# A change to a kernel

A Trainium2 kernel in raw Bass. Each change is traced through the code before it is run; then its result is given, and at the end why.

## The inputs

From the reference program:

~~~python
D_MODEL = 1024
BATCH = 1
SEQ = 256
DEPTH = 2
N_MIXERS = 4
RMS_EPS = 1e-6
D_FF = ((8 * D_MODEL // 3 + 255) // 256) * 256
DA_HEAD_DIM = 64
DA_HEADS = D_MODEL // (2 * DA_HEAD_DIM)
DA_QBLOCK = 128
RT_HEADS = 4
RT_KEY_DIM = D_MODEL // RT_HEADS
RT_VAL_DIM = 2 * RT_KEY_DIM
RT_CHUNK = 128
SG_WIDTH = 3 * D_MODEL
SG_GROUPS = 8
SG_CHUNK = 128
LRU_WIDTH = ((4 * D_MODEL // 3 + 255) // 256) * 256
LRU_BLOCK = 128
LRU_BLOCKS = LRU_WIDTH // LRU_BLOCK
CONV_WIDTH = 4
RG_C = 8.0
DEPTH_2 = 1
CHUNK = 64
N_PAST_CHUNKS = 8
BAND = (N_PAST_CHUNKS + 1) * CHUNK
ATT_HEADS = 8
ATT_HEAD_DIM = 64
ATT_WIDTH = ATT_HEADS * ATT_HEAD_DIM
MAX_REL = 256
N_REL = 2 * MAX_REL + 1
DN_HEADS = 4
DN_HEAD_DIM = 128
DN_WIDTH = DN_HEADS * DN_HEAD_DIM
CONV_K = 4
D_FF_2 = 4 * D_MODEL
EPS = 1e-6
SPLITS = [ATT_WIDTH, 2 * ATT_WIDTH, 3 * ATT_WIDTH,
          3 * ATT_WIDTH + 3 * DN_WIDTH,
          3 * ATT_WIDTH + 4 * DN_WIDTH,
          3 * ATT_WIDTH + 4 * DN_WIDTH + DN_HEADS]
def setup_inputs(seed=0):
    out = dict(first_inputs(seed))
    for name, value in second_inputs(seed + 1).items():
        if name != "x":
            out[name + "_2"] = value
    return out
def setup_inputs(seed=0):
    import zlib
    import numpy as np
    out = dict(_drawn_inputs(seed))
    spreads = {}
    factors = {'ffn1_norm': 2.981,
     'ffn2_norm': 4.856,
     'da_q_gain': 2.907,
     'da_k_gain': 2.851,
     'da_subln': 3.195,
     'rt_subln': 32.218,
     'att_q_gain_2': 3.797,
     'att_k_gain_2': 3.771,
     'att_out_gain_2': 21.867,
     'dn_out_gain_2': 32.512,
     'rel_bias_2': 7.787,
     'dn_a_log_2': 5.125,
     'ffn_norm_gain_2': 8.0}
    for name, (base, spread) in spreads.items():
        noise = np.random.default_rng([zlib.crc32(name.encode()), seed]).standard_normal(out[name].shape)
        drawn = base * np.exp(spread * noise) if base else spread * noise
        out[name] = __import__('jax').numpy.asarray(drawn.astype(out[name].dtype))
    for name, factor in factors.items():
        out[name] = (out[name] * factor).astype(out[name].dtype)
    return out
~~~

## The kernel

This version passes the check below. Parts that the changes do not touch are left out, as marked.

~~~python
from contextlib import ExitStack
import numpy as np
import concourse.bass as bass
from concourse import mybir
ALU = mybir.AluOpType
ACT = mybir.ActivationFunctionType
AX_X = mybir.AxisListType.X
F32 = mybir.dt.float32
F32R = mybir.dt.float32r
P = 128
T = 256
D = 1024
KD = D // P
EPS = 1e-6
RING = 3
BLOCK = 2048
FF = 2816
FFC = FF // 256
# ... lines 19 to 22 left out
CHUNK = 64
# ... lines 24 to 26 left out
LEVELS = 6
MASKED = -1e30
C_IDENT = 0
C_CUM = C_IDENT + P
C_LAST = C_CUM + P
C_OWN_IDENT = C_LAST + P
C_OWN_CUM = C_OWN_IDENT + CHUNK
C_LEVEL = C_OWN_CUM + CHUNK
C_END = C_LEVEL + LEVELS * CHUNK
def constants():
    j = np.arange(P)[:, None]
# ... lines 38 to 45 stand in the diff
    for n in range(LEVELS):
        half = 1 << n
        table[:, C_LEVEL + n * CHUNK:C_LEVEL + (n + 1) * CHUNK] = (
# ... lines 49 to 53 left out
    decay = np.where(dist[:, None, :] >= 0, gamma[None, :, None] ** np.maximum(dist, 0)[:, None, :], 0.0)
# ... lines 55 to 59 left out
def first_then_second_block(nc, A, out):
    ctx = ExitStack()
    with ctx:
        def sb(name, shape, dt=F32):
            return ctx.enter_context(nc.sbuf_tensor(name, shape, dt))
        def sem(name):
            return ctx.enter_context(nc.semaphore(name))
# ... lines 67 to 70 left out
        xg = sb("xg", [P, 2, D])
# ... lines 72 to 74 left out
        with nc.sbuf_tensor("relu", [P, 2, 512], F32) as relu:
# ... lines 76 to 78 left out
        square = hid[:, :, :].rearrange("p t n -> p (t n)")
# ... lines 80 to 83 left out
        table = sb("table", [P, C_END])
        room = sb("room", [P, 2 * 6144])
        rstd_row = room[:, 2 * 6144 - T:2 * 6144]
        qT = sb("qT", [P, 8, T])
        kT = sb("kT", [P, 8, T])
        bias = sb("bias", [P, 8, T])
# ... lines 90 to 113 left out
        da_proj, at = carve(0, 2, 3072)
        prob, at = carve(at, 2, 2, 384)
        prob1, at = carve(at, 384)
        mixed, at = carve(at, 2, 384)
        mixT, at = carve(at, 384)
        head_out, at = carve(at, 2, P)
        da_lam, at = carve(at, 4, DA_DH)
        lam_prod, at = carve(at, 2, DA_DH)
        subln, at = carve(at, P)
        rt_q, at = carve(0, 2, D)
        rt_k, at = carve(at, 2, D)
        rt_v, at = carve(at, 2, RT_H * RT_DV)
        rt_g, at = carve(at, 2, RT_H * RT_DV)
# ... lines 127 to 136 left out
        mx_dn, at = carve(0, 3, 2, 512)
        mx_gate, at = carve(at, 2, 512)
        mx_att, at = carve(at, 3, 2, 512)
        free = at
        conv_in, at = carve(at, 12, CONV_K - 1 + T)
        conv_v, at = carve(at, 4, T)
        conv_out = [qT[:, 4:8, :], kT[:, 4:8, :], conv_v]
        dn_qhT, dn_khT = qT[:, 4:8, :], kT[:, 4:8, :]
        prob_a = [carve(at, 384)[0], carve(at + 384, 384)[0], carve(free + 1536, 384)[0]]
# ... lines 146 to 148 left out
        def by_pair(ap):
            return ap.rearrange("p (u n) -> p u n", u=8)
        def flat(ap):
            return ap.rearrange("p a b -> p (a b)")
# ... lines 153 to 171 stand in the diff
        dn_gain = late[:, 640:768]
        gain_rows = late[0:64, 0:P]
        conv_w = sb("conv_w", [P, CONV_K * 12])
        a_log = sb("a_log", [P, DN_H])
        dt_bias = sb("dt_bias", [P, DN_H])
        att_gain = sb("att_gain", [P, 2])
        tail_w = sb("tail_w", [P, KD, 8])
# ... lines 179 to 185 stand in the diff
        ea = sb("ea", [P, DN_H])
        att_max = sb("att_max", [P, 8, 2])
        att_sum = sb("att_sum", [P, 2, 8])
        att_recip = sb("att_recip", [P, 2, 8])
        bank = [ctx.enter_context(nc.psum_tensor(f"bank{i}", [P, 512], F32)) for i in range(8)]
        ident = table[:, C_IDENT:C_IDENT + P]
# ... lines 192 to 269 left out
        mx_exprow = sem("mx_exprow")
# ... lines 271 to 275 left out
        mx_zero = sem("mx_zero")
# ... lines 277 to 284 left out
        mx_ktail = sem("mx_ktail")
        mx_back_psum = sem("mx_back_psum")
        mx_back = sem("mx_back")
        mx_gram = sem("mx_gram")
        mx_attT = sem("mx_attT")
# ... lines 290 to 292 left out
        mx_MT = sem("mx_MT")
        mx_Y = sem("mx_Y")
        mx_Ysb = sem("mx_Ysb")
        mx_Z = sem("mx_Z")
        mx_inv = sem("mx_inv")
# ... lines 298 to 303 stand in the diff
        mx_O = sem("mx_O")
        mx_SU = sem("mx_SU")
        mx_state = sem("mx_state")
# ... lines 307 to 366 left out
        def quarter(ap, b):
            return ap[:, 4 * b:4 * b + 4, :]
        def wide(ap):
            return ap.unsqueeze(2).to_broadcast([P, ap.shape[1], P])
# ... lines 371 to 374 left out
        def _(sp):
            def claim(n, turns):
                sp.wait_ge(lo_ready, n + 1 + RING * turns)
            def load_in_pair(n, w, j, c, turns=0):
                claim(n, turns)
                rows = w.rearrange("(j k p) n -> j p k n", k=4, p=P)[j]
                dst = raw[:, n % RING, :].rearrange("p (k h n) -> p k h n", k=4, h=2)
# ... lines 382 to 384 left out
            def load_in(n, w, j, col, turns=0):
                claim(n, turns)
                rows = w.rearrange("(j k p) n -> j p k n", k=4, p=P)[j]
                dst = raw[:, n % RING, :].rearrange("p (k n) -> p k n", k=4)
# ... lines 389 to 396 left out
            def load_first_half(kh):
                rows = ffn_weights[0][0].rearrange("(j k p) n -> j p k n", k=4, p=P)[0]
                dst = raw[:, 0, :].rearrange("p (k h n) -> p k h n", k=4, h=2)
# ... lines 400 to 476 left out
        def _(act):
# ... lines 478 to 521 left out
            def ffn(f, n0):
                cb = FFC * f
                def silu(c, i=0, at=4):
                    for b in range(4):
# ... lines 526 to 533 left out
                        else:
                            dst = (relu, relu, hid)[b][:, 0, b % 2 * T:b % 2 * T + T]
# ... lines 536 to 594 left out
            def read_chunk(n0, m0, m, dst, func=ACT.Copy, pair=None):
                for t in range(2):
# ... lines 597 to 602 left out
                    src = bank[(m % 3 if pair is None else pair) * 2 + t]
                    act.activation(dst[:, t, :], src[:, :], func, scale=rstd[:, t:t + 1])\
                        .then_inc(proj_read, 1)
            def da():
                n0, n1 = first["da_in"], first["da_out"]
                def read(m):
                    read_chunk(n0, 0, m, da_proj[:, :, da_cols[m]:da_cols[m] + 512], pair=da_pair[m])
# ... lines 610 to 615 left out
                def turned_q(c):
                    act.wait_ge(qk_turned, 2 * c + 1)
                    act.activation(qT[:, 2 * c:2 * c + 2, :].rearrange("p h n -> p (h n)"), bank[(6, 0, 0, 2)[c]][:, :], ACT.Copy,
                                   scale=da_gain[:, 0:1]).then_inc(qT_ready, 1)
                def exponentials(i, m):
# ... lines 621 to 623 left out
                    for b in range(2):
                        cols = slice(0, P) if b == 0 else slice(P, 384)
                        act.activation(prob[:, i % 2, m, cols], bank[6 + m][:, cols], ACT.Exp,
                                       bias=neg_max[:, i % 2, 2 * m + b:2 * m + b + 1],
# ... lines 628 to 698 left out
            def rt():
                n0, n1 = first["rt_in"], first["rt_out"]
                def turned_y(h):
                    dst, _, at = rt_yT[h]
# ... lines 703 to 739 left out
            def mix():
# ... lines 741 to 753 left out
                def silu(s):
                    act.wait_ge(mx_conv, 12 * s + 12)
                    act.activation(flat(conv_out[s]), flat(conv_out[s]), ACT.Silu).then_inc(mx_silu, 1)
# ... lines 757 to 761 left out
                def squares(s):
# ... lines 763 to 765 left out
                    act.activation(flat(sq8), flat(dn_tok[s]), ACT.Square).then_inc(mx_dnsq, 1)
                def probabilities(i):
                    act.wait_ge(mx_max, 2 * i + 2)
                    for b in range(2):
                        cols = slice(0, P) if b == 0 else slice(P, 384)
                        act.activation(prob_a[i % 3][:, cols], prob_a[i % 3][:, cols], ACT.Exp, scale=-1.0,
                                       bias=att_max[:, i, b:b + 1], accum_out=att_sum[:, b, i:i + 1])\
                                           .then_inc(mx_P, 1)
                def turned_probabilities(h):
# ... lines 775 to 777 left out
                    act.activation(probT, bank[2][:, 0:384], ACT.Copy).then_inc(mx_PT, 1)
# ... lines 779 to 793 left out
                dst = [mx_dn[:, m, :, :] for m in range(3)] + [mx_att[:, m, :, :] for m in range(3)] + [mx_gate]
                def read(m):
                    read_chunk(n0, 18, m, dst[m], ACT.Silu if m == 6 else ACT.Copy, mx_pair[m])
                for m in range(3):
# ... lines 798 to 800 left out
                    if m == 0:
                        act.wait_ge(mx_small, MX_SMALL)
                        act.activation(tail_hi[:, :, :], tail_w[:, :, :], ACT.Copy).then_inc(mx_tail_hi, 1)
                    read(m)
                act.wait_ge(mx_tail, 1)
                act.activation(tail_row, bank[6][0:8, 0:T], ACT.Copy).then_inc(mx_tail_sb, 1)
# ... lines 807 to 812 left out
                act.activation(conv_w[:, :], bank[7][:, 0:48], ACT.Copy).then_inc(mx_convw, 1)
                act.wait_ge(mx_zero, 1)
# ... lines 815 to 818 left out
                act.activation(ez, uu, ACT.Exp, scale=-1.0).then_inc(mx_exp, 1)
                act.activation(dd.rearrange("p (t h) -> p t h", t=2), tail_ab[:, :, 4:8], ACT.Exp, scale=-1.0)\
                    .then_inc(mx_exp, 1)
                act.activation(ea[:, :], a_log[:, :], ACT.Exp).then_inc(mx_exp, 1)
                act.wait_ge(mx_onep, 1)
                act.activation(ln, uu, ACT.Ln).then_inc(mx_ln, 1)
# ... lines 825 to 832 left out
                read(4)
# ... lines 834 to 836 left out
                act.wait_ge(mx_dec, 1)
                act.activation(edec, dec, ACT.Exp).then_inc(mx_etail, 1)
                act.wait_ge(mx_last_diff, 1)
# ... lines 840 to 851 stand in the diff
                squares(1)
                read(6)
                for c in range(2):
                    act.wait_ge(mx_aT_psum, 2 * c + 1)
                    act.activation(flat(qT[:, 2 * c:2 * c + 2, :]), bank[2 - 2 * c][:, :], ACT.Copy, scale=att_gain[:, 0:1])\
                        .then_inc(mx_aq, 1)
                for s in range(2):
                    for t in range(2):
                        act.wait_ge(mx_back_psum, 2 * s + t + 1)
                        act.activation((dn_qhT, dn_khT)[s][:, :, t * P:t * P + P], by_four(bank[4 + s * 2 + t][:, :]),
                                       ACT.Copy).then_inc(mx_back, 1)
                probabilities(0)
                turned_probabilities(0)
                probabilities(1)
                for n in range(1, LEVELS):
                    act.wait_ge(mx_Y, n)
# ... lines 868 to 893 stand in the diff
                split(n1 + 4)
                split(n1 + 5)
            act.sem_inc(proj_read, 6)
# ... lines 897 to 905 left out
            act.dma_start(table[:, P:], A["c_table"][:, P:]).then_inc(table_full, 16)
# ... lines 907 to 923 left out
        def _(pool):
# ... lines 925 to 939 left out
            def da():
# ... lines 941 to 947 left out
                pool.tensor_copy(diag_bias, bias[:, :, 0:P]).then_inc(bias_full, 1)
                pool.wait_ge(bias_full, 17)
                def q_squares(half):
# ... lines 951 to 953 left out
                    for t in range(2):
                        q = da_proj[:, t, half * 512:half * 512 + 512]
                        pool.tensor_tensor(xg[:, t, 0:512], q, q, ALU.mult).then_inc(qk_square, 1)
# ... lines 957 to 995 left out
            def mix():
# ... lines 997 to 1001 left out
                pool.memset(bias[0:CHUNK, :, 0:CHUNK], MASKED).then_inc(mx_bias, 1)
                pool.wait_ge(mx_bias, 17)
                def att_squares(s):
# ... lines 1005 to 1013 left out
                    pool.tensor_tensor(att_rs[:, at], att_ss[:, at], neghalf[:, 0:16], ALU.pow).then_inc(qk_rnorm, 1)
                att_squares(0)
                att_squares(1)
                for s in range(2):
                    pool.wait_ge(mx_dnss, s + 1)
                    link(pool.tensor_scalar(dn_ss[:, s, :], dn_ss[:, s, :], EPS, None, ALU.add))
                    ins = pool.tensor_tensor(dn_rstd[:, s, :], dn_ss[:, s, :], neghalf[:, 0:8], ALU.pow)
                    if s == 0:
                        link(ins)
# ... lines 1023 to 1035 stand in the diff
                pool.wait_ge(mx_MT, 4)
                for t in range(2):
                    pool.tensor_tensor(by_four(mx_gate[:, t, :]), by_four(mx_gate[:, t, :]),
                                       dn_gain[:, :].unsqueeze(1).to_broadcast([P, 4, P]), ALU.mult)\
                                           .then_inc(mx_gate_gain, 1)
                pool.wait_ge(mx_aoss, 2)
                link(pool.tensor_scalar(meansq[:, :], head_ss[:, :], 1.0 / 512, EPS, ALU.mult, ALU.add))
# ... lines 1043 to 1045 left out
                pool.tensor_tensor(dn_rstd[:, 0, :], dn_ss[:, 0, :], neghalf[:, 0:8], ALU.pow).then_inc(mx_or, 1)
# ... lines 1047 to 1056 left out
        def _(dve):
# ... lines 1058 to 1066 left out
            def split(n, turns=0):
                dve.wait_ge(hi_ready, n + 1 + RING * turns)
                dve.tensor_tensor(w_lo[:, n % RING, :], raw[:, n % RING, :], w_hi[:, n % RING, :].bitcast(F32),
                                  ALU.subtract).then_inc(lo_ready, 1)
# ... lines 1071 to 1114 left out
            def norm(g, scale=None, n=None):
                def lo(half):
                    for k in range(4 * half, 4 * half + 4):
                        dve.wait_ge(xt_hi_ready, 8 * g + k + 1)
                        dve.scalar_tensor_tensor(xT_lo[:, k, :], turned_x(k), gain_of(g, k), xT_hi[:, k, :].bitcast(F32),
                                                 ALU.mult, ALU.subtract).then_inc(xt_lo_ready, 1)
# ... lines 1121 to 1150 left out
            def ffn(f, n0):
# ... lines 1152 to 1183 left out
                last = FFC - 2
# ... lines 1185 to 1190 left out
            def da():
# ... lines 1192 to 1210 left out
                def mix_maps(h):
# ... lines 1212 to 1216 left out
                    for b in range(2):
                        cols = slice(0, P) if b == 0 else slice(P, 384)
                        last = dve.tensor_scalar(prob1[:, cols], prob[:, h % 2, 1, cols], recip_lam[:, b:b + 1],
# ... lines 1220 to 1238 left out
                def maxima(i):
                    for m in range(2):
                        dve.wait_ge(scores_ready, 2 * i + m + 1)
                        if i >= 2 and m == 0:
                            dve.wait_ge(da_exp, 4 * (i - 1))
                        for b in range(2):
                            cols = slice(0, P) if b == 0 else slice(P, 384)
                            dve.tensor_reduce(neg_max[:, i % 2, 2 * m + b:2 * m + b + 1], bank[6 + m][:, cols],
                                              AX_X, ALU.max, negate=True).then_inc(da_max, 1)
# ... lines 1248 to 1352 left out
            def mix():
# ... lines 1354 to 1356 left out
                def log_decay():
                    dve.wait_ge(mx_exp, 3)
                    dve.tensor_scalar(uu, ez, 1.0, None, ALU.add).then_inc(mx_onep, 1)
                    link(dve.tensor_scalar(beta, dd, 1.0, None, ALU.add))
                    dve.reciprocal(beta, beta).then_inc(mx_beta, 1)
# ... lines 1362 to 1375 left out
                def convolve(s):
                    dve.wait_ge(mx_conv_in, s + 1)
                    dve.wait_ge(mx_conv_in2, s + 1)
                    for j in range(1, CONV_K):
                        for k in range(4):
# ... lines 1381 to 1385 left out
                            dst = conv_out[s][:, k, :]
                            dve.scalar_tensor_tensor(dst, conv_in[:, c, j:j + T], conv_w[:, 12 * j + c:12 * j + c + 1],
                                                     dst, ALU.mult, ALU.add).then_inc(mx_conv, 1)
                def att_sum_squares(u):
                    dve.wait_ge(qk_square, 8 + u + 1)
                    dve.tensor_reduce(att_ss[:, 8 * u:8 * u + 8], att_square.rearrange("p (g d) -> p g d", d=AT_DH),
                                      AX_X, ALU.add).then_inc(qk_sumsq, 1)
# ... lines 1393 to 1399 left out
                def sum_squares(s):
                    dve.wait_ge(mx_dnsq, s + 1)
                    dve.tensor_reduce(dn_ss[:, s, :], sq8, AX_X, ALU.add).then_inc(mx_dnss, 1)
                def level_mask(n):
                    if n > 2:
                        dve.wait_ge(mx_Y, n - 2)
                    dve.tensor_tensor(dn_MT[n % 2], dn_AT, level[n], ALU.mult).then_inc(mx_MT, 1)
                def maxima(i):
                    dve.wait_ge(mx_S, i + 1)
                    if i >= 3:
                        dve.wait_ge(mx_PT_psum, i - 2)
                    for b in range(2):
                        cols, first_key = ((slice(0, P), P - 1), (slice(P, 384), T - 1))[b]
                        biased_maximum(prob_a[i % 3][:, cols], bank[i % 2][:, cols], bias[:, i, first_key::-1],
                                       att_max[:, i, b:b + 1]).then_inc(mx_max, 1)
                def att_out(g):
# ... lines 1416 to 1418 left out
                    for t in range(2):
                        dve.tensor_tensor(att_y[:, t, g * 256:g * 256 + 256].rearrange("p (g d) -> p g d", d=AT_DH),
# ... lines 1421 to 1452 stand in the diff
                    split(n0 + 2 + u)
                    if u == 1:
                        dve.wait_ge(mx_tail_hi, 1)
                        dve.tensor_tensor(tail_lo[:, :, :], tail_w[:, :, :], tail_hi[:, :, :].bitcast(F32), ALU.subtract)\
                            .then_inc(mx_tail_lo, 1)
                dve.wait_ge(mx_ab, 2)
                link(dve.tensor_tensor(by_t(zz), tail_ab[:, :, 0:4], each_t(dt_bias[:, :]), ALU.add))
                dve.scalar_tensor_tensor(uu, zz, -1.0, zz, ALU.mult, ALU.max).then_inc(mx_abs, 1)
# ... lines 1461 to 1470 left out
                dve.tensor_copy(dec, bank[6][:, 16:24]).then_inc(mx_dec, 1)
                convolve(1)
# ... lines 1473 to 1478 stand in the diff
                    for r in halves:
                        last = dve.tensor_tensor(quarter(dn_LT, b)[r], by_four(bank[4 + b][:, :])[r, :, r],
                                                 dec[r, 4 * b:4 * b + 4].unsqueeze(2).to_broadcast([CHUNK, 4, CHUNK]),
                                                 ALU.subtract)
                link(last)
                dve.tensor_scalar(flat(dn_LT), flat(dn_LT), 0.0, None, ALU.min).then_inc(mx_diff, 1)
# ... lines 1485 to 1488 left out
                dve.wait_ge(mx_etail, 2)
                link(dve.tensor_tensor(bed, beta, edec, ALU.mult))
# ... lines 1491 to 1497 stand in the diff
                dve.tensor_tensor(flat(dn_AT), flat(dn_LT), bank[2][:, :], ALU.mult).then_inc(mx_masked, 1)
                sum_squares(0)
                att_normalise(0)
                att_normalise(1)
                for t in range(2):
                    dve.wait_ge(mx_tok_psum, 4 + t + 1)
                    dve.tensor_tensor(quarter(dn_vbeta, t), by_four(bank[4 + t][:, :]), wide(beta[:, 4 * t:4 * t + 4]), ALU.mult)\
                        .then_inc(mx_vbeta, 1)
                sum_squares(1)
                for s in range(2):
                    dve.wait_ge(mx_dnr, s + 1)
                    dve.wait_ge(mx_tok, 4)
                    dve.tensor_tensor(dn_tok[s], dn_tok[s], wide(dn_rstd[:, s, :]), ALU.mult).then_inc(mx_dnn, 1)
# ... lines 1511 to 1517 left out
                dve.wait_ge(mx_gram, 1)
                link(dve.tensor_tensor(flat(dn_AT), flat(dn_AT), bank[4][:, :], ALU.mult))
                dve.tensor_tensor(dn_X, dn_AT, level[0], ALU.mult).then_inc(mx_N0, 1)
                dve.wait_ge(mx_N0, 1)
                link(dve.tensor_tensor(dn_XT, own_idents, dn_X, ALU.subtract))
                level_mask(1)
                dve.wait_ge(mx_N0T, 1)
# ... lines 1525 to 1531 stand in the diff
                    if n == 4:
# ... lines 1533 to 1566 stand in the diff
                        at = (slice(None), slice(4 * p, 4 * p + 4), slice(t * P, t * P + P))
                        dve.tensor_tensor(xT_lo[at], by_four(bank[b + t][:, :]), xT_hi[at].bitcast(F32), ALU.subtract)\
                            .then_inc(yT_lo, 1)
                turned_output(0, 0)
                for t in range(2):
                    dve.wait_ge(mx_osq, t + 1)
                    dve.tensor_reduce(dn_ss[:, 0, 4 * t:4 * t + 4], by_four(square[:, t * 512:t * 512 + 512]), AX_X,
                                      ALU.add).then_inc(mx_oss, 1)
# ... lines 1575 to 1601 left out
        def _(pe):
# ... lines 1603 to 1619 left out
            def in_block(n, j, banks, turns=0, norm=None, done=None):
                wait_block(n, turns)
                hi, lo = by_four(w_hi[:, n % RING, :]), by_four(w_lo[:, n % RING, :])
                for t in range(2):
                    if norm is not None and j == 0 and t == 1:
                        turn(norm, 1)
                    tok = slice(t * P, t * P + P)
# ... lines 1627 to 1634 left out
            def out_block(n, lhs, k0, start, stop, turns=0, norm=None, accs=range(4)):
# ... lines 1636 to 1638 left out
                for q in accs:
                    if q == 3 and norm is not None:
                        turn(norm, 0)
                    tok = slice(q % 2 * P, q % 2 * P + P)
# ... lines 1643 to 1766 left out
            def da():
                n0 = first["da_in"]
                both = ident_r.unsqueeze(1).to_broadcast([P, 2, P])
                def out_part(h, q):
# ... lines 1771 to 1778 left out
                    tok = slice(q % 2 * P, q % 2 * P + P)
# ... lines 1780 to 1785 left out
                def half_block(u, t):
# ... lines 1787 to 1795 left out
                    tok = slice(t * P, t * P + P)
# ... lines 1797 to 1966 left out
            def mix():
# ... lines 1968 to 2000 left out
                def to_tokens(s):
                    pe.wait_ge(mx_silu, s + 1)
                    for t in range(2):
                        for h in range(4):
                            tr = pe.transpose(bank[4 + s % 2 * 2 + t][:, h * P:h * P + P],
                                              conv_out[s][:, h, t * P:t * P + P], ident)
                        tr.then_inc(mx_tok_psum, 1)
# ... lines 2008 to 2031 left out
                def values_2(h):
# ... lines 2033 to 2035 left out
                    v = mx_att[:, 2, :, h * AT_DH:h * AT_DH + AT_DH]
                    o = [bank[3][:, h % 4 * P + t * AT_DH:h % 4 * P + (t + 1) * AT_DH] for t in range(2)]
# ... lines 2038 to 2074 stand in the diff
                            tr = pe.transpose(bank[b + t][:, k * P:k * P + P], src[:, t, k * P:k * P + P], ident)
                        tr.then_inc(yT_psum, 1)
                for m in range(7):
                    for j in range(2):
# ... lines 2079 to 2095 left out
                        elif m == 4:
                            pe.wait_ge(mx_g, 1)
                            pe.wait_ge(table_full, 32)
                            pe.matmul(bank[6][:, 16:24], cum, gg, start=True, stop=True).then_inc(mx_cum, 1)
                        elif m == 5 and j == 0:
                            pe.wait_ge(mx_dec, 1)
                            pe.matmul(bank[6][:, 24:32], last_row, dec, start=True, stop=True).then_inc(mx_last, 1)
                            pe.wait_ge(mx_conv_in, 3)
# ... lines 2104 to 2115 stand in the diff
                            to_tokens(2)
                        if j == 0 and m > 3:
                            pe.wait_ge(proj_read, 6 + 2 * (18 + m))
# ... lines 2119 to 2136 left out
                for b, rhs in ((4, dn_khT), (7, dn_qhT)):
                    for u in range(8):
                        for r in halves:
                            tok = slice(u // 4 * P + r.start, u // 4 * P + r.stop)
                            mm = pe.matmul(bank[b][r, u * CHUNK:u * CHUNK + CHUNK], dn_khT[:, u % 4, tok],
                                           rhs[:, u % 4, tok], start=True, stop=True)
                    mm.then_inc(mx_gram, 1)
# ... lines 2144 to 2150 left out
                for n in range(1, LEVELS):
                    pe.wait_ge(mx_MT, n)
                    if n == 1:
                        pe.wait_ge(mx_inv0, 1)
                    else:
                        pe.wait_ge(mx_inv, 2 * n - 3)
                    by_chunk(bank[4], dn_MT[n % 2], dn_X).then_inc(mx_Y, 1)
# ... lines 2158 to 2194 stand in the diff
                pe.wait_ge(mx_y, 4)
                turn_output(1, dn_y, 6)
                out_block(n1 + 1, (xT_hi, xT_lo), 2, False, False, accs=(1, 2, 3))
# ... lines 2198 to 2239 left out
~~~

## The check

Each version is built for the chip and then run in the instruction-level simulator with its race detector on. The run must end, and the outputs must be finite and agree with the reference within bounds. A version can fail by a data race, a semaphore race, a deadlock, NaN or inf, wrong values, a read of memory that it has not written, or a refusal by the build. The simulator fills memory that was never written with NaN and refuses most reads of bytes that still belong to an earlier tile. The race detector takes semaphore waits and drains, with what follows from them, as order. Queue order serves between TensorE's matmuls and transposes, except in the row-tile case below; on another engine it does not order a compute instruction's write after an earlier compute instruction's read, whatever the distance. It also counts as data races, when nothing orders them, two engines on one PSUM bank and 32-partition quadrant, reads included; two matmuls from different row tiles of one tiling mode into one bank and quadrant; and two Pool instructions in which different Q7 cores both read or both write the same 16 partitions, the cores being counted from each operand's start partition. A wait on an engine's compute instruction covers its earlier compute instructions. Most reads of SBUF or PSUM bytes last written under another tensor's name are refused, padding included.

## Change 1, to the kernel above

~~~diff
--- before.py
+++ after.py
@@ -38,8 +38,8 @@
     i = np.arange(P)[None, :]
     table = np.zeros((P, C_END), np.float32)
     table[:, C_IDENT:C_IDENT + P] = i == j
-    table[:, C_CUM:C_CUM + P] = (j <= i) & (j // CHUNK == i // CHUNK)
-    table[:, C_LAST:C_LAST + P] = j == (i // CHUNK) * CHUNK + CHUNK - 1
+    table[:, C_CUM:C_CUM + P] = j <= i
+    table[:, C_LAST:C_LAST + P] = j == P - 1
     jc, ic = j % CHUNK, i[:, :CHUNK]
     table[:, C_OWN_IDENT:C_OWN_IDENT + CHUNK] = ic == jc
     table[:, C_OWN_CUM:C_OWN_CUM + CHUNK] = jc <= ic
@@ -153,19 +153,24 @@
         dn_tok = [by_pair(room[:, s * 1024:s * 1024 + 1024]) for s in range(3)]
         dn_kbe, dn_ktail, dn_vbeta = dn_tok
         dn_AT = by_pair(room[:, free:free + 512])
-        dn_attT = by_pair(room[:, free + 1024:free + 1536])
+        dn_attT = by_pair(room[:, 5120:6144])
         dn_X = by_pair(room[:, free + 2048:free + 2560])
         dn_XT = by_pair(flat(conv_v)[:, 0:512])
         dn_LT = by_pair(xg[:, 0, 0:512])
         dn_exprow = by_pair(xg[:, 1, :])
-        dn_Y = by_pair(flat(dn_khT)[:, 0:512])
-        dn_val = by_pair(room[:, free:free + 1024])
-        dn_kcT = [by_pair(room[:, free + 2048 + c * 512:free + 2560 + c * 512]) for c in range(2)]
-        dn_state, dn_vnew = [xg[:, 0, 0:512], flat(kT[:, 4:6, :])], xg[:, 0, 512:1024]
+        dn_Y = by_pair(room[:, free + 512:free + 1024])
+        halves = [slice(0, CHUNK), slice(CHUNK, P)]
+        first_half, second_half = halves
+        dn_cross_LT = by_pair(xg[first_half, 0, 512:1024])
+        dn_cross_AT = by_pair(flat(conv_v)[first_half, 512:1024])
+        dn_XT_whole = by_pair(flat(dn_khT))
+        dn_val = room[:, free:free + 512]
+        dn_kcT = room[:, free + 2560:free + 3072].rearrange("p (h n) -> p h n", h=4)
+        dn_state = xg[:, 0, 0:512]
+        dn_vnew = [square[:, 0:512], room[:, free + 2048:free + 2560]]
         dn_y = room[:, 0:1024].rearrange("p (t n) -> p t n", t=2)
         sq8 = by_pair(square)
         dn_MT = [by_pair(square[:, 0:512]), by_pair(square[:, 512:1024])]
-        halves = [slice(0, CHUNK), slice(CHUNK, P)]
         att_y = mx_att[:, 0, :, :]
         out_gain = late[:, 0:512]
         conv_row = late[0:CONV_K * 12, 512:640]
@@ -179,7 +184,7 @@
         tail_hi = sb("tail_hi", [P, KD, 8], F32R)
         tail_lo = sb("tail_lo", [P, KD, 8], F32R)
         small = sb("small", [P, 24, 8])
-        (ab, zz, ez, uu, ln, dd, gg, beta, dec, etail, edec, bed, dn_ss, dn_rstd, att_ss, att_rs) = (
+        (neg_dec, zz, ez, uu, ln, dd, gg, beta, dec, etail, edec, bed, dn_ss, dn_rstd, att_ss, att_rs) = (
             [small[:, n, :] for n in range(12)] + [small[:, n:n + 2, :] for n in (12, 14)]
             + [small[:, n:n + 4, :].rearrange("p a b -> p (a b)") for n in (16, 20)])
         tail_ab = sb("tail_ab", [P, 2, 8])
@@ -298,6 +303,11 @@
         mx_val = sem("mx_val")
         mx_valsb = sem("mx_valsb")
         mx_kc = sem("mx_kc")
+        mx_cross_LT = sem("mx_cross_LT")
+        mx_cross_AT = sem("mx_cross_AT")
+        mx_cross_att = sem("mx_cross_att")
+        mx_cross_Y = sem("mx_cross_Y")
+        mx_cross_X = sem("mx_cross_X")
         mx_qd = sem("mx_qd")
         mx_KS = sem("mx_KS")
         mx_vnew = sem("mx_vnew")
@@ -840,12 +850,16 @@
                 act.activation(etail, etail, ACT.Exp).then_inc(mx_etail, 1)
                 act.wait_ge(mx_rows, 1)
                 act.wait_ge(mx_diff, 1)
-                for b in range(2):
-                    act.activation(flat(quarter(dn_exprow, b)), bank[4 + b][:, :], ACT.Exp).then_inc(mx_exprow, 1)
+                act.activation(flat(quarter(dn_exprow, 1)), bank[5][:, :], ACT.Exp).then_inc(mx_exprow, 1)
                 act.activation(flat(dn_LT), flat(dn_LT), ACT.Exp).then_inc(mx_exprow, 1)
                 split(n0 + 13)
+                for u in range(8):
+                    at = u % 4 * P + CHUNK
+                    cross = act.activation(dn_cross_LT[:, u, :], bank[4 + u // 4][first_half, at:at + CHUNK], ACT.Exp,
+                                           bias=neg_dec[first_half, u:u + 1])
+                cross.then_inc(mx_cross_LT, 1)
+                read(5)
                 tokens(0)
-                read(5)
                 silu(2)
                 squares(0)
                 tokens(1)
@@ -868,26 +882,27 @@
                     act.activation(flat(dn_Y), bank[4][:, :], ACT.Copy).then_inc(mx_Ysb, 1)
                     if n <= 3:
                         split(n1 + n - 1)
+                    if n + 1 == LEVELS:
+                        probabilities(6)
                     turned_probabilities(n)
-                    probabilities(n + 1)
-                probabilities(7)
-                act.wait_ge(mx_val, 1)
-                for b in (1, 0):
-                    if b == 0:
-                        act.wait_ge(mx_vnew, 1)
-                    act.activation(flat(quarter(dn_val, b)), bank[4 + b][:, :], ACT.Copy).then_inc(mx_valsb, 1)
+                    probabilities(n + 1 if n + 1 < LEVELS else 7)
                 turned_probabilities(6)
+                act.wait_ge(mx_Z, 2 * LEVELS - 1)
+                act.activation(dn_XT_whole[first_half, :, second_half], by_pair(bank[5][first_half, :]), ACT.Copy,
+                               scale=-1.0).then_inc(mx_cross_X, 1)
                 turned_probabilities(7)
+                act.wait_ge(mx_val, 2)
+                act.activation(dn_val, bank[5][:, :], ACT.Copy).then_inc(mx_valsb, 1)
                 act.wait_ge(mx_ao, 4)
                 for t in range(2):
                     act.activation(relu[:, 0, :], att_y[:, t, :], ACT.Square, accum_out=head_ss[:, t:t + 1])\
                         .then_inc(mx_aoss, 1)
                     act.wait_ge(mx_aoss, t + 1)
-                act.wait_ge(mx_O, 2)
+                act.wait_ge(mx_O, 1)
                 act.wait_ge(mx_dnss, 2)
                 act.activation(square[:, 0:512], bank[4][:, :], ACT.Square).then_inc(mx_osq, 1)
                 turned_output(0, 0)
-                act.wait_ge(mx_O, 4)
+                act.wait_ge(mx_O, 2)
                 act.activation(square[:, 512:1024], bank[5][:, :], ACT.Square).then_inc(mx_osq, 1)
                 turned_output(1, 6)
                 split(n1 + 3)
@@ -1023,13 +1038,16 @@
                         ins = pool.tensor_scalar(dn_rstd[:, 0, :], dn_rstd[:, 0, :], DN_D ** -0.5, None, ALU.mult)
                     ins.then_inc(mx_dnr, 1)
                 pool.wait_ge(mx_back_psum, 4)
-                pool.tensor_tensor(dn_kbe, dn_tok[1], wide(bed), ALU.mult).then_inc(mx_ktail, 1)
-                pool.wait_ge(mx_ktail, 1)
-                pool.tensor_tensor(dn_ktail, dn_tok[1], wide(etail), ALU.mult).then_inc(mx_ktail, 1)
-                pool.wait_ge(mx_MT, 2)
-                pool.tensor_tensor(dn_qhT[:, :, 0:P], dn_qhT[:, :, 0:P], quarter(dn_exprow, 0), ALU.mult)\
+                pool.tensor_tensor(quarter(dn_kbe, 1), quarter(dn_tok[1], 1), wide(bed[:, 4:8]), ALU.mult)\
                     .then_inc(mx_ktail, 1)
-                pool.wait_ge(mx_MT, 3)
+                pool.tensor_tensor(quarter(dn_ktail, 0), quarter(dn_tok[1], 0), wide(etail[:, 0:4]), ALU.mult)\
+                    .then_inc(mx_ktail, 1)
+                pool.wait_ge(mx_ktail, 2)
+                pool.memset(dn_attT[second_half, :, first_half], 0.0).then_inc(mx_zero, 1)
+                pool.wait_ge(mx_zero, 2)
+                pool.wait_ge(mx_gram, 4)
+                pool.memset(dn_XT_whole[second_half, :, first_half], 0.0).then_inc(mx_zero, 1)
+                pool.wait_ge(mx_zero, 3)
                 pool.tensor_tensor(dn_qhT[:, :, P:T], dn_qhT[:, :, P:T], quarter(dn_exprow, 1), ALU.mult)\
                     .then_inc(mx_qd, 1)
                 pool.wait_ge(proj_read, 6 + 2 * 25)
@@ -1421,32 +1439,6 @@
                                           bank[3][:, :].rearrange("p (h t d) -> p t h d", h=4, t=2)[:, t],
                                           att_recip[:, t, 4 * g:4 * g + 4].unsqueeze(2).to_broadcast([P, 4, AT_DH]),
                                           ALU.mult).then_inc(mx_ao, 1)
-                def new_values(n):
-                    t, r = n // 2, slice(n % 2 * CHUNK, n % 2 * CHUNK + CHUNK)
-                    if n == 0:
-                        dve.wait_ge(mx_val, 1)
-                        dve.tensor_copy(dn_vnew[r, :], bank[4][r, :]).then_inc(mx_vnew, 1)
-                    else:
-                        if n == 1:
-                            dve.wait_ge(mx_valsb, 2)
-                        dve.wait_ge(mx_KS, n)
-                        if n >= 2:
-                            dve.wait_ge(mx_O, n - 1)
-                        dve.tensor_tensor(dn_vnew[r, :], flat(quarter(dn_val, t))[r, :], bank[6][r, :], ALU.subtract)\
-                            .then_inc(mx_vnew, 1)
-                def new_state(n):
-                    t, last = n // 2, n % 2 * CHUNK + CHUNK - 1
-                    dve.wait_ge(mx_SU, n + 1)
-                    if n == 0:
-                        dve.tensor_copy(dn_state[0], bank[7][:, :]).then_inc(mx_state, 1)
-                    else:
-                        dve.wait_ge(mx_O, n)
-                        for h in range(4):
-                            at = slice(h * P, h * P + P)
-                            dve.wait_ge(mx_state, 4 * (n - 1) + 1)
-                            decay = dn_exprow[:, 4 * t + h, last:last + 1]
-                            dve.scalar_tensor_tensor(dn_state[n % 2][:, at], dn_state[(n - 1) % 2][:, at], decay, bank[7][:, at],
-                                                     ALU.mult, ALU.add).then_inc(mx_state, 1)
                 norm(6, None, n0 + 1)
                 dve.memset(conv_in[:, :, 0:3], 0.0).then_inc(mx_zero, 1)
                 for u in range(6):
@@ -1473,6 +1465,7 @@
                 att_sum_squares(0)
                 dve.wait_ge(mx_dec, 1)
                 dve.wait_ge(mx_last, 1)
+                dve.tensor_scalar(neg_dec, dec, -1.0, None, ALU.mult)
                 dve.tensor_tensor(etail, bank[6][:, 24:32], dec, ALU.subtract).then_inc(mx_last_diff, 1)
                 dve.wait_ge(mx_rows, 1)
                 for b in range(2):
@@ -1491,7 +1484,7 @@
                 att_sum_squares(2)
                 att_sum_squares(3)
                 dve.wait_ge(table_full, 32)
-                dve.wait_ge(mx_exprow, 3)
+                dve.wait_ge(mx_exprow, 2)
                 link(dve.tensor_tensor(dn_LT, dn_LT, sum_mask, ALU.mult))
                 dve.wait_ge(mx_rows, 2)
                 dve.wait_ge(mx_conv, 36)
@@ -1525,7 +1518,9 @@
                 dve.tensor_tensor(dn_X, own_idents, by_pair(bank[5][:, :]), ALU.subtract).then_inc(mx_inv0, 1)
                 maxima(1)
                 dve.wait_ge(mx_gram, 2)
-                dve.tensor_tensor(flat(dn_attT), flat(dn_LT), bank[7][:, :], ALU.mult).then_inc(mx_attT, 1)
+                for r in halves:
+                    own = dve.tensor_tensor(dn_attT[r, :, r], dn_LT[r], by_pair(bank[7][r, :]), ALU.mult)
+                own.then_inc(mx_attT, 1)
                 for n in range(1, LEVELS):
                     if n + 1 < LEVELS:
                         level_mask(n + 1)
@@ -1533,34 +1528,52 @@
                         att_out(0)
                     elif n > 1:
                         split(n1 + min(n - 2, 2))
-                    for z, (dst, src) in enumerate(((dn_X, bank[5]), (dn_XT, bank[6]))):
-                        if z or n + 1 < LEVELS:
-                            dve.wait_ge(mx_Z, min(2 * n - 1 + z, 2 * LEVELS - 3))
+                    if n + 1 < LEVELS:
+                        for z, (dst, src) in enumerate(((dn_X, bank[5]), (dn_XT, bank[6]))):
+                            dve.wait_ge(mx_Z, 2 * n - 1 + z)
                             if n > 1:
                                 dve.wait_ge(mx_inv, 2 * n - 3 + z)
                             dve.tensor_tensor(flat(dst), flat(dst), src[:, :], ALU.subtract).then_inc(mx_inv, 1)
-                        elif n + 1 == LEVELS:
-                            maxima(6)
-                            maxima(7)
-                    if n + 1 < LEVELS:
+                        if n == 1:
+                            dve.wait_ge(mx_gram, 3)
+                            dve.wait_ge(mx_cross_LT, 1)
+                            dve.tensor_tensor(dn_cross_AT, dn_cross_LT, by_pair(bank[7][first_half, :]), ALU.mult)\
+                                .then_inc(mx_cross_AT, 1)
                         maxima(n + 1)
-                new_values(0)
-                dve.wait_ge(mx_val, 2)
-                dve.wait_ge(mx_inv, 2 * LEVELS - 3)
-                for b in (1, 0):
-                    dve.tensor_copy(flat(dn_kcT[b]), bank[6 + b][:, :]).then_inc(mx_kc, 1)
-                new_state(0)
+                    else:
+                        maxima(6)
+                        maxima(7)
+                        dve.wait_ge(mx_Z, 2 * n - 1)
+                        dve.wait_ge(mx_inv, 2 * n - 3)
+                        dve.tensor_tensor(dn_X[first_half], dn_X[first_half], by_pair(bank[5][first_half, :]), ALU.subtract)\
+                            .then_inc(mx_inv, 1)
+                        dve.wait_ge(mx_Z, 2 * n)
+                        dve.wait_ge(mx_inv, 2 * n - 2)
+                        for r in halves:
+                            own = dve.tensor_tensor(dn_XT_whole[r, :, r], dn_XT[r], by_pair(bank[6][r, :]), ALU.subtract)
+                        own.then_inc(mx_inv, 1)
+                dve.wait_ge(mx_Y, LEVELS)
+                dve.tensor_tensor(dn_Y[second_half], by_pair(bank[4][second_half, :]),
+                                  beta[second_half, :].unsqueeze(2).to_broadcast([CHUNK, 8, CHUNK]), ALU.mult)\
+                    .then_inc(mx_cross_Y, 1)
+                dve.wait_ge(mx_gram, 4)
+                dve.tensor_tensor(dn_attT[first_half, :, second_half], dn_cross_LT, by_pair(bank[7][first_half, :]), ALU.mult)\
+                    .then_inc(mx_cross_att, 1)
+                dve.wait_ge(mx_val, 1)
+                dve.tensor_copy(dn_vnew[0], bank[4][:, :]).then_inc(mx_vnew, 1)
                 att_out(1)
-                new_values(1)
-                new_state(1)
-                new_values(2)
+                dve.wait_ge(mx_val, 3)
+                dve.tensor_copy(flat(dn_kcT), bank[6][:, :]).then_inc(mx_kc, 1)
+                dve.wait_ge(mx_SU, 1)
+                dve.tensor_copy(dn_state, bank[7][:, :]).then_inc(mx_state, 1)
+                dve.wait_ge(mx_KS, 1)
+                dve.wait_ge(mx_valsb, 1)
+                dve.tensor_tensor(dn_vnew[1], dn_val, bank[6][:, :], ALU.subtract).then_inc(mx_vnew, 1)
                 dve.wait_ge(mx_aor, 1)
                 dve.wait_ge(mx_ao, 4)
                 for t in range(2):
                     dve.scalar_tensor_tensor(att_y[:, t, :], att_y[:, t, :], head_rstd[:, t:t + 1], out_gain[:, :],
                                              ALU.mult, ALU.mult).then_inc(mx_ay, 1)
-                new_state(2)
-                new_values(3)
                 def turned_output(p, b):
                     for t in range(2):
                         dve.wait_ge(yT_hi, 8 + 2 * p + t + 1)
@@ -2038,37 +2051,18 @@
                     pe.matmul(o[0], probT[:, 0:P], v[:, 0, :], start=True, stop=True)
                     pe.matmul(o[1], probT[:, P:T], v[:, 0, :], start=True, stop=False)
                     pe.matmul(o[1], probT[:, T:384], v[:, 1, :], start=False, stop=True).then_inc(mx_AV, 1)
-                def recur(n):
-                    t, r = n // 2, slice(n % 2 * CHUNK, n % 2 * CHUNK + CHUNK)
-                    tok = slice(t * P + r.start, t * P + r.stop)
-                    if n:
-                        if n == 1:
-                            pe.wait_ge(mx_kc, 2)
-                            pe.wait_ge(mx_qd, 1)
-                        pe.wait_ge(mx_state, 4 * (n - 1) + 1)
-                        for h in range(4):
-                            mm = pe.matmul(bank[6][r, h * P:h * P + P], dn_kcT[n % 2][:, 4 * t + h, :],
-                                           dn_state[(n - 1) % 2][:, h * P:h * P + P], start=True, stop=True)
-                        mm.then_inc(mx_KS, 1)
-                        for h in range(4):
-                            at = slice(h * P, h * P + P)
-                            pe.matmul(bank[4 + t][r, at], dn_qhT[:, h, tok], dn_state[(n - 1) % 2][:, at],
-                                      start=h == 0, stop=False)
-                    else:
-                        pe.wait_ge(mx_kc, 1)
-                    pe.wait_ge(mx_vnew, n + 1)
-                    if n < 3:
-                        for h in range(4):
-                            mm = pe.matmul(bank[7][:, h * P:h * P + P], dn_ktail[r, 4 * t + h, :],
-                                           dn_vnew[r, h * P:h * P + P], start=True, stop=True)
-                        mm.then_inc(mx_SU, 1)
-                    if n == 0:
-                        pe.wait_ge(mx_valsb, 2)
+                def cross_gram(rhs):
+                    for u in range(8):
+                        tok = [slice(u // 4 * P + r.start, u // 4 * P + r.stop) for r in halves]
+                        mm = pe.matmul(bank[7][first_half, u * CHUNK:u * CHUNK + CHUNK], dn_khT[:, u % 4, tok[0]],
+                                       rhs[:, u % 4, tok[1]], start=True, stop=True)
+                    mm.then_inc(mx_gram, 1)
+                def by_head(dst, lhsT, rhs, start=True, stop=True):
                     for h in range(4):
                         at = slice(h * P, h * P + P)
-                        mm = pe.matmul(bank[4 + t][r, at], dn_attT[r, 4 * t + h, :], dn_vnew[r, at],
-                                       start=n == 0, stop=n == 0 or h == 3)
-                    mm.then_inc(mx_O, 1)
+                        mm = pe.matmul(dst[:, at], lhsT[:, h, :], rhs[:, at], start=start and (stop or h == 0),
+                                       stop=stop and (start or h == 3))
+                    return mm
                 def turn_output(p, src, b):
                     for t in range(2):
                         for k in range(4):
@@ -2104,12 +2098,12 @@
                             pe.wait_ge(mx_conv_in2, 3)
                             rows(dec, 4)
                             own_rows(beta, 2)
-                        elif m == 5:
-                            pe.wait_ge(mx_exprow, 2)
-                            to_tokens(0)
                         elif m == 6 and j == 0:
                             pe.wait_ge(mx_last_diff, 1)
                             pe.wait_ge(mx_convw, 1)
+                            pe.wait_ge(mx_exprow, 1)
+                            pe.wait_ge(mx_cross_LT, 1)
+                            to_tokens(0)
                             to_tokens(1)
                         elif m == 6:
                             pe.wait_ge(mx_tok, 2)
@@ -2158,37 +2152,63 @@
                     values_2(n - 1)
                     if n % 2:
                         pair_scores((n + 1) // 2)
+                    if n == 1:
+                        pe.wait_ge(mx_attT, 1)
+                        cross_gram(dn_khT)
+                    elif n == 2:
+                        pe.wait_ge(mx_cross_AT, 1)
+                        cross_gram(dn_qhT)
                     pe.wait_ge(mx_Ysb, n)
                     if n > 1:
                         pe.wait_ge(mx_inv, 2 * n - 2)
                     if n + 1 < LEVELS:
                         by_chunk(bank[5], dn_XT, dn_Y).then_inc(mx_Z, 1)
+                    else:
+                        for u in range(8):
+                            mm = pe.matmul(bank[5][first_half, u * CHUNK:u * CHUNK + CHUNK], dn_XT[first_half, u, :],
+                                           dn_Y[first_half, u, :], start=True, stop=True)
+                        mm.then_inc(mx_Z, 1)
                     by_chunk(bank[6], dn_Y, dn_XT).then_inc(mx_Z, 1)
                     values(n)
                 pe.wait_ge(mx_inv, 2 * LEVELS - 3)
-                pe.wait_ge(mx_ktail, 2)
-                pe.wait_ge(mx_attT, 1)
                 for u in range(8):
-                    for r in halves:
-                        mm = pe.matmul(bank[4 + u // 4][r, u % 4 * P:u % 4 * P + P], dn_XT[r, u, :], dn_vbeta[r, u, :],
-                                  start=True, stop=True)
-                mm.then_inc(mx_val, 1)
+                    mm = pe.matmul(bank[4][second_half, u * CHUNK:u * CHUNK + CHUNK], dn_cross_AT[:, u, :],
+                                   dn_X[first_half, u, :], start=True, stop=True)
+                mm.then_inc(mx_Y, 1)
                 values_2(5)
                 values(6)
+                pe.wait_ge(mx_cross_Y, 1)
+                pe.wait_ge(mx_inv, 2 * LEVELS - 2)
                 for u in range(8):
-                    for c, r in enumerate(halves):
-                        mm = pe.matmul(bank[6 + c][:, u * CHUNK:u * CHUNK + CHUNK], dn_kbe[r, u, :], dn_XT[r, u, :],
-                                       start=True, stop=True)
-                mm.then_inc(mx_val, 1)
+                    mm = pe.matmul(bank[5][first_half, u * CHUNK:u * CHUNK + CHUNK], dn_Y[second_half, u, :],
+                                   dn_XT_whole[second_half, u, second_half], start=True, stop=True)
+                mm.then_inc(mx_Z, 1)
                 values_2(6)
                 values(7)
-                recur(0)
+                pe.wait_ge(mx_zero, 3)
+                pe.wait_ge(mx_cross_X, 1)
+                for t in range(2):
+                    by_head(bank[4 + t], quarter(dn_XT_whole, t), flat(quarter(dn_vbeta, t))).then_inc(mx_val, 1)
                 values_2(7)
-                recur(1)
-                recur(2)
+                pe.wait_ge(mx_ktail, 2)
+                for h in range(4):
+                    mm = pe.matmul(bank[6][:, h * P:h * P + P], dn_kbe[:, 4 + h, :], dn_XT_whole[:, 4 + h, :],
+                                   start=True, stop=True)
+                mm.then_inc(mx_val, 1)
+                pe.wait_ge(mx_cross_att, 1)
+                pe.wait_ge(mx_vnew, 1)
+                by_head(bank[7], quarter(dn_ktail, 0), dn_vnew[0]).then_inc(mx_SU, 1)
+                by_head(bank[4], quarter(dn_attT, 0), dn_vnew[0]).then_inc(mx_O, 1)
+                pe.wait_ge(mx_kc, 1)
+                pe.wait_ge(mx_state, 1)
+                by_head(bank[6], dn_kcT, dn_state).then_inc(mx_KS, 1)
+                pe.wait_ge(mx_qd, 1)
+                pe.wait_ge(mx_valsb, 1)
+                by_head(bank[5], dn_qhT[:, :, P:T], dn_state, stop=False)
+                pe.wait_ge(mx_vnew, 2)
+                by_head(bank[5], quarter(dn_attT, 1), dn_vnew[1], start=False).then_inc(mx_O, 1)
                 pe.wait_ge(mx_ay, 2)
                 turn_output(0, att_y, 0)
-                recur(3)
                 pe.wait_ge(yT_lo, 8 + 2)
                 out_block(n1, (xT_hi, xT_lo), 0, True, False)
                 out_block(n1 + 1, (xT_hi, xT_lo), 2, False, False, accs=(0,))
~~~

### Trace

1. The hunks, in order.
- Constants: `C_CUM` becomes a 128-wide triangle; `C_LAST` picks row 127.
- Layout: `dn_attT` moves to room 5120:6144 and `dn_Y` to free+512. New views are `dn_cross_LT` (xg), `dn_cross_AT` (conv_v 512:1024) and `dn_XT_whole` (kT[4:8]). `dn_val`, `dn_kcT`, `dn_state` and `dn_vnew` are re-cut.
- `ab` is renamed `neg_dec`; five `mx_cross_*` semaphores are added.
- ACT: one `dn_exprow` Exp dropped; eight cross Exps read banks 4/5; tail reworked.
- Pool: quartered kbe/ktail, two memsets on `mx_zero`, qhT scaled for P:T only.
- DVE: `new_values`/`new_state` removed; `neg_dec`; cross products; new tail.
- PE: `recur` removed; `cross_gram`, `by_head`; `to_tokens(0)` moved; new tail on banks 4 to 7.

2. Offsets. `free` = 3072+1024+3072 = 7168. `conv_in` is 12×259 = 3108 wide, ending 10276; `conv_v` is 10276:11300. `prob_a[2]` is 8704:9088.
- `dn_AT` 7168:7680, `dn_Y` 7680:8192, `dn_X` and `dn_vnew[1]` 9216:9728, `dn_kcT` 9728:10240. None touches `prob_a[2]`.
- `dn_attT` 5120:6144 is `mx_att[:, 1]`, the attention keys. Nothing is newly allocated.

3. Is `neg_dec` ordered before ACT reads it? The write `dve.tensor_scalar(neg_dec, dec, -1.0, ...)` carries no increment, but the next DVE instruction increments `mx_last_diff`. ACT passes `act.wait_ge(mx_last_diff, 1)` before the cross Exps, and that wait covers earlier DVE instructions. `dec` is covered by `dve.wait_ge(mx_dec, 1)`.

4. Banks 4/5 at the Exps. DVE reads them for `dn_LT`, then increments `mx_diff`, which ACT waits for. `to_tokens(0)` overwrites banks 4/5 after `mx_exprow` 1 and `mx_cross_LT` 1. ACT gives `mx_exprow` two increments, so DVE's wait for 2 is the `dn_LT` Exp. The body of `tokens` is left out; `tokens(0)` now follows `read(5)`, and PE's `to_tokens(0)` needs only earlier ACT work, so the printed lines show no cycle.

5. Pool.
- `dn_kbe` quarter 1 (into `dn_tok[0]`) reads `dn_tok[1]` quarter 1; `dn_ktail` quarter 0 is in place. The bytes are disjoint and every operand starts at partition 0.
- The memsets start at partition 64, so their cores differ from their neighbours'. Waits `mx_ktail` 2, `mx_zero` 2 and `mx_zero` 3 separate each from the previous Pool instruction.
- `mx_zero`: DVE's memset gives 1; Pool's 2 and 3 come behind `mx_back_psum` 4. That is PE work after `mx_conv_in` 3, whose increments are left out; ACT's `mx_zero` 1 wait precedes `mx_exp` and so `mx_g`.
- The `dn_attT` memset overwrites attention keys. Their last readers are the transposes behind `mx_aT_psum`, whose lines are left out.
- The removed waits `mx_MT` 2 and 3 are replaced by `mx_gram` 4, after the last PE read of `dn_khT` and of the unscaled `dn_qhT` (`cross_gram(dn_qhT)`). `dn_exprow` is ordered through `mx_cross_AT`, then `mx_cross_LT`.

6. Bank 7 in the loop. Gram 2 is written, and DVE reads it and increments `mx_attT` 1. PE runs `cross_gram(dn_khT)` (gram 3). DVE at n=1 reads after gram 3 and increments `mx_cross_AT`; PE at n=2 writes gram 4. DVE reads it late (`mx_cross_att`), and PE waits for that before `by_head(bank[7], ...)`. DVE at n=1 needs `mx_Z` 2, which PE issues without `mx_cross_AT`, so there is no cycle. The bank used by `pair_scores` is left out; `maxima` reads banks 0/1.

7. Counts at LEVELS=6. `mx_Z` gives 2 per level, so n=5 yields 9 (bank 5, first half) and 10 (bank 6); the cross product is 11, matching ACT's `2 * LEVELS - 1`. `mx_inv` gives 8 after n=4, then 9 (`dn_X` first half) and 10 (`dn_XT_whole` diagonals). PE waits 9, then 10. `mx_Y` reaches 6 at the cross matmul, matching DVE.

8. The n=5 trip. PE rewrites bank 5 after `mx_inv` 8. Bank 4's second half is rewritten after `mx_Ysb` 5. DVE writes `dn_Y[second_half]` after `mx_Y` 6, a later matmul than Z 10, which read `dn_Y`. DVE's writes to `dn_XT_whole` follow Z 9, hence `cross_gram`. Pool's memset there covers columns 0:64 of rows 64:128, DVE's covers 64:128 of those rows.

9. Row tiles. The new Z 9 matmuls use rows 0:64 into bank 5, first half; Z 11 uses rows 64:128 into the same quadrants. The Trainium skill, "PSUM — Partial Sum Buffer", says different row tiles need software order on one bank. It exists: Z 9, DVE `mx_inv` 9, PE waits 10 before Z 11. The cross matmul writes bank 4's second half from rows 0:64, where `by_chunk` wrote from rows 64:128; `mx_Y` 5, ACT, `mx_Ysb` 5 orders them. DVE inputs in SBUF share start partitions in every new instruction.

10. Tail, bank by bank.
- Bank 4: val 1 written after `mx_cross_Y`; DVE copies (`mx_vnew` 1); O 1 follows that wait; ACT squares after `mx_O` 1, also covering PE's reads of `dn_vnew[0]` in `square`.
- Bank 5: val 2 after `mx_cross_X`; ACT copies to `dn_val` (`mx_valsb`); PE waits before `by_head(bank[5], ..., stop=False)`. There start is set only at h=0; the second call accumulates.
- Bank 6: val 3 after `mx_inv` 10; DVE copy (`mx_kc`); KS after that wait; DVE reads; `turn_output(1, dn_y, 6)` comes after `mx_vnew` 2.
- Bank 7: SU, DVE copy, `mx_state`.

11. Overwrites in the tail. `dn_vnew[0]` replaces `dn_MT[0]`, last read at n=4 and written at `mx_MT` 4, both before val 1. `dn_val` replaces `dn_AT`, last read at `mx_MT` 5, which PE waited for. `dn_state` replaces `dn_LT`, read by DVE before `mx_attT`, and DVE's `mx_SU` wait follows it through PE. `dn_vnew[1]` replaces `dn_X`, read at Y 6, before KS. `dn_cross_LT` in xg[0] 512:1024 is written early; earlier users of those bytes are left out.

12. Cycle check in the tail. PE `values_2(6)` needs `turned_probabilities(6)`, placed before ACT's Z 11 wait. `values(7)` precedes PE's `mx_cross_X` wait, and ACT issues that before `turned_probabilities(7)`. `probabilities(6)` precedes `turned_probabilities(5)`; `maxima(6)` needs `mx_PT_psum` 4, and `maxima(7)` 5, both from earlier `values`. `mx_qd` precedes Pool's later waits.

13. Values. With a 128-token chunk the inverse transposed has off-diagonal block −X11ᵀ A21ᵀ X22ᵀ. The `dn_cross_AT` entry [j,i] is k_j·k_i·exp(dec_i−dec_j), with the exponent not positive for i later. Y = beta·(cross_ATᵀ X11) = A21 X11. Z 11 = Yᵀ X22ᵀ, and ACT negates it: correct. The mask on the diagonal uses differences within a half, unchanged by the wider cumulative sum. Tile 0 starts from zero state, so only its `ktail` and tile 1's `kbe` and decayed q are needed. The signs inside `sum_mask` are left out; `dn_X = ident − N0ᵀ` fits a positive A.

14. Weighing. No printed access lacks an order, the counts agree and the algebra holds. The riskiest new access is Pool's memset over the attention keys, ordered only by `pool.wait_ge(mx_back_psum, 4)` against readers that are left out. Next is Z 11 across row tiles, closed by `pe.wait_ge(mx_inv, 2 * LEVELS - 2)`. The forecast is a pass, with a data race the likeliest alternative.

Verdict before the run: it passes the check (chance of passing: 66 in 100).

### Result

The version passed the check. It also gave the right result on a Trainium2 chip.

## Why change 1 passed

A near version failed with a data race:

~~~text
RaceCondition: Single-core race (core 0)
WRITE(xg) without proper synchronization with prior op READ(xg) which is DVE instruction #929, but this WRITE is only synchronized with DVE instructions through #928.
Prior Instruction I-3877 : DVE TensorTensor wait:S[mx_gram]>=4 out=[dt.float32@room_set+5184:[[12288, 64], [128, 8], [1, 64]]] in=[dt.float32@xg_set+512:[[2048, 64], [1, 512]], dt.float32@bank7_set:[[512, 64], [1, 512]]] op=AluOpType.mult  update:S[mx_cross_att]++1
Current Instruction I-3879 : DVE TensorCopy wait:S[mx_val]>=1 out=[dt.float32@xg_set+512:[[2048, 128], [1, 512]]] in=[dt.float32@bank4_set:[[512, 128], [1, 512]]]  update:S[mx_vnew]++1
~~~

From that version to this one:

~~~diff
--- before.py
+++ after.py
@@ -168,5 +168,5 @@
         dn_kcT = room[:, free + 2560:free + 3072].rearrange("p (h n) -> p h n", h=4)
         dn_state = xg[:, 0, 0:512]
-        dn_vnew = [xg[:, 0, 512:1024], room[:, free + 2048:free + 2560]]
+        dn_vnew = [square[:, 0:512], room[:, free + 2048:free + 2560]]
         dn_y = room[:, 0:1024].rearrange("p (t n) -> p t n", t=2)
         sq8 = by_pair(square)
~~~

The change re-cuts many buffers onto bytes that earlier tiles used, and the placement of `dn_vnew[0]` was the weak point. In the near version it was `xg[:, 0, 512:1024]`, whose first 64 partitions are `dn_cross_LT`. DVE reads those bytes in `dve.tensor_tensor(dn_attT[first_half, :, second_half], dn_cross_LT, ...)`, I-3877, which increments `mx_cross_att`. The next DVE data instruction, `dve.tensor_copy(dn_vnew[0], bank[4][:, :])`, I-3879, wrote them with only `mx_val` >= 1 before it. PE waits for `mx_cross_att` only after its `mx_val` increments, so DVE's wait for `mx_val` reaches back to DVE #928, not to the reader #929.

The deciding rule is the check's: outside TensorE, queue order does not order a compute instruction's write after an earlier compute instruction's read. The Trainium skill page "VectorE: DVE Perf Modes" measures the same-engine read-after-write hazard and does not cover this direction; no chip run of the near version is shown.

The line `dn_vnew = [square[:, 0:512], ...]` moves the write onto `dn_MT[0]`. DVE last wrote it at `mx_MT` 4 and PE last read it in `by_chunk(bank[4], dn_MT[n % 2], dn_X)` at n=4. That matmul precedes the `mx_val` matmuls on PE, so `dve.wait_ge(mx_val, 1)` covers both. The later ACT square into these bytes waits for `mx_O` 1, after PE's last read of `dn_vnew[0]`.

The trace in hindsight. Step 11 decided it, ordering `dn_vnew[0]` over `dn_MT[0]` through `mx_val` 1; step 10 closed the later square through `mx_O` 1. Step 14 ranked the `dn_attT` memset as riskiest, while the near version broke at the placement of `dn_vnew[0]`. Steps 4, 5, 6, 11 and 13 rested on left-out lines: `tokens`, the readers of the attention keys, the bank of `pair_scores`, earlier users of `xg[0]` 512:1024 and the sign of `sum_mask`. The pass settles these for the simulator's check, and the chip run gave right values.

To carry over. When a change places a new buffer on bytes that another view used, find the last reader of those bytes, on the same engine included, and trace a semaphore chain from that reader to the new write. A wait on a PE semaphore covers a reader on another engine only if PE waited for that reader, directly or through a chain, before that increment.
